# A change to a kernel

A Trainium2 kernel in Tile. Each change is traced through the code before it is run; then its result is given, and at the end why.

## The inputs

From the reference program:

~~~python
D_MODEL = 1024
BATCH = 1
SEQ = 512
DEPTH = 2
CHUNK = 64
N_EVEN = (DEPTH + 1) // 2
N_ODD = DEPTH // 2
EPS = 1e-6
POOL_WIDTH = D_MODEL // 2
POOL_WINDOWS = (2, 4, 8, 16)
POOL_N_GROUPS = len(POOL_WINDOWS)
POOL_GROUP = POOL_WIDTH // POOL_N_GROUPS
ATT_HEAD_DIM = 64
ATT_HEADS = (D_MODEL // 2) // ATT_HEAD_DIM
ATT_WIDTH = ATT_HEADS * ATT_HEAD_DIM
ATT_PREV_CHUNKS = 8
REL_CLIP = 256
MIX_IN = POOL_WIDTH + 3 * ATT_WIDTH
MIX_OUT = POOL_WIDTH + ATT_WIDTH
SSM_EXPAND = 2
SSM_D_INNER = SSM_EXPAND * D_MODEL
SSM_HEAD_DIM = 64
SSM_HEADS = SSM_D_INNER // SSM_HEAD_DIM
SSM_GROUPS = 8
SSM_HEADS_PER_GROUP = SSM_HEADS // SSM_GROUPS
SSM_D_STATE = 128
SSM_D_CONV = 4
SSM_CONV_DIM = SSM_D_INNER + 2 * SSM_GROUPS * SSM_D_STATE
SSM_IN = SSM_D_INNER + SSM_CONV_DIM + SSM_HEADS
DT_MIN = 0.001
DT_MAX = 0.1
MOE_GROUPS = 4
MOE_EXPERTS_PER_GROUP = 8
MOE_EXPERTS = MOE_GROUPS * MOE_EXPERTS_PER_GROUP
MOE_TOP_K = 2
MOE_D_FF = D_MODEL // 8
N_EVEN_2 = (DEPTH + 1) // 2
def setup_inputs(seed=0):
    out = dict(first_inputs(seed))
    for name, value in second_inputs(seed + 1).items():
        if name != "x":
            out[name + "_2"] = value
    return out
def setup_inputs(seed=0):
    import zlib
    import numpy as np
    out = dict(_drawn_inputs(seed))
    spreads = {}
    factors = {'pool_scale': 3.438,
     'rel_bias': 4.537,
     'ssm_conv_b': 5.634,
     'ssm_norm_w': 2.728,
     'moe_b_group': 6.864,
     'moe_b_expert': 6.677,
     'ev_q_norm_2': 8.0,
     'ev_k_norm_2': 8.0,
     'ev_v_norm_2': 3.865,
     'od_a_re_2': 64.0,
     'od_log_dt_2': 18.171,
     'od_b_re_2': 29.136,
     'od_b_im_2': 28.168,
     'od_c_re_2': 29.672,
     'od_c_im_2': 29.168,
     'ffn_conv_b_2': 3.437,
     'od_a_im_2': 6.325}
    for name, (base, spread) in spreads.items():
        noise = np.random.default_rng([zlib.crc32(name.encode()), seed]).standard_normal(out[name].shape)
        drawn = base * np.exp(spread * noise) if base else spread * noise
        out[name] = __import__('jax').numpy.asarray(drawn.astype(out[name].dtype))
    for name, factor in factors.items():
        out[name] = (out[name] * factor).astype(out[name].dtype)
    return out
~~~

## The kernel

This version passes the check below. Parts that the changes do not touch are left out, as marked.

~~~python
import math
from contextlib import ExitStack
import numpy as np
import concourse.bass as bass
import concourse.tile as tile
from concourse import mybir
F32 = mybir.dt.float32
F32R = mybir.dt.float32r
I32 = mybir.dt.int32
AF = mybir.ActivationFunctionType
ALU = mybir.AluOpType
PSUM = bass.MemoryType.PSUM
DRAM = bass.MemoryType.DRAM
ADD, MUL, SUB, MAX, MIN = ALU.add, ALU.mult, ALU.subtract, ALU.max, ALU.min
T = 512
EPS = 1e-6
# ... lines 17 to 33 left out
    at = 0
# ... lines 35 to 103 left out
def build(tc, A, out, dbg=None, upto=None, cap=CAP):
    with ExitStack() as ctx:
        _build(ctx, tc, A, out, dbg or {}, upto, cap)
def _build(ctx, tc, A, out, dbg, upto, cap):
    nc = tc.nc
    V, S, G, PE = nc.vector, nc.scalar, nc.gpsimd, nc.tensor
    def pool(stack, name, **kw):
        return stack.enter_context(tc.tile_pool(name=name, bufs=1, reuse_waits="tile", **kw))
    cp = pool(ctx, "const")
# ... lines 113 to 115 left out
    dp = pool(ctx, "dram", space=DRAM)
    def tl(p, shape, tag, bufs=1, dt=F32):
        return p.tile(list(shape), dt, name=tag, tag=tag, bufs=bufs)
    def f_(tag="f", bufs=8, n=T):
        return tl(fp, [128, n], tag, bufs)
    phase = {}
    def ps_(tag="ps", bufs=3):
        return tl(pp if tag in ("ps", "pm") else phase["px"], [128, T], tag, bufs)
    def dump(name, aps):
        if name in dbg:
            for c, ap in enumerate(aps):
                nc.sync.dma_start(dbg[name][c], ap)
    cols = tl(cp, A["cols"].shape, "cols")
    nc.scalar.dma_start(cols, A["cols"])
    def C(name, j=0, n=1):
        o = _COLS[name][0]
        return cols[:, o + j:o + j + n]
# ... lines 133 to 139 stand in the diff
    ident = tl(cp, [128, 128], "ident")
    V.tensor_scalar(ident, jp, 0.0, None, op0=ALU.is_equal)
    before = tl(cp, [128, 128], "before")
    V.tensor_scalar(before, jp, 0.0, None, op0=ALU.is_gt)
    upto_m = tl(cp, [128, 128], "upto_m")
    V.tensor_scalar(upto_m, jp, 0.0, None, op0=ALU.is_ge)
    cmask = tl(cp, [128, 128], "cmask")
    V.tensor_scalar(cmask, jp, 0.0, -1e30, op0=ALU.is_gt, op1=MUL)
    ones = tl(cp, [128, 128], "ones")
    V.memset(ones, 1.0)
    blk2 = tl(cp, [128, 2], "blk2")
# ... lines 151 to 153 left out
    def split(src, hi, lo, scale=None):
# ... lines 155 to 160 left out
    def hl(p, bufs, src=None, scale=None):
        hi = tl(p, [128, T], "hi", bufs, F32R)
        lo = tl(p, [128, T], "lo", bufs, F32R)
        if src is not None:
            split(src, hi, lo, scale)
        return hi, lo
# ... lines 167 to 173 left out
    def lin(src, acts, m=128, ps=None):
        if ps is None:
            ps = ps_()
        nk = len(acts)
        k = 0
        while k < nk:
            n = min(8, nk - k)
            wh, wl = wload(src[:, k * m:(k + n) * m], n * m)
            for j in range(n):
                h, l = acts[k + j]
                a, b = wh[:, j * m:(j + 1) * m], wl[:, j * m:(j + 1) * m]
                first, last = k + j == 0, k + j == nk - 1
                PE.matmul(ps[:m], a, h, start=first, stop=False)
                PE.matmul(ps[:m], a, l, start=False, stop=False)
                PE.matmul(ps[:m], b, h, start=False, stop=last)
            k += n
        return ps
    def newton(v, n, tag):
        i = tl(fp, [128, n], tag + "i", 2, I32)
        V.tensor_scalar(i, v.bitcast(I32), 1, None, op0=ALU.logical_shift_right)
# ... lines 194 to 200 stand in the diff
        return y
    def sumsq(srcs, scale=None):
        acc = f_("acc", 1)
        for c, x in enumerate(srcs):
            q = acc if c == 0 else f_()
            if scale is None:
                S.activation(q, x, AF.Square)
            else:
                S.activation(q, x, AF.Square, scale=scale[:, c:c + 1])
            if c:
                V.tensor_tensor(acc, acc, q, op=ADD)
        st = ps_("pm", 2)
        for i in range(4):
            PE.matmul(st[:, i:i + 1], acc[:, i * 128:(i + 1) * 128], ones[:, 0:1], start=True, stop=True)
        return st
    def rstd_of(st, n=1024.0, eps=EPS, w=4, tag="rs"):
        v = tl(fp, [128, w], tag + "v", 2)
        V.tensor_scalar(v, st[:, :w], 1.0 / n, eps, op0=MUL, op1=ADD)
        return newton(v, w, tag)
    def bcast(y, tag="rb", bufs=1, p_=None):
        p = ps_("pm", 2)
        for i in range(4):
            PE.transpose(p[:, i * 128:(i + 1) * 128], y[:, i:i + 1].to_broadcast([128, 128]), ident)
        if tag is None:
            return p
        r = tl(p_ or fp, [128, T], tag, bufs)
        S.activation(r, p, AF.Copy)
        return r
    cact = tl(cp, [128, 8], "cact")
# ... lines 230 to 236 stand in the diff
            if k == 0:
                eng.tensor_scalar(acc, w, cact[:, 0:1], 1.0, op0=MUL, op1=MUL)
            elif eng is V:
                V.scalar_tensor_tensor(acc, w, cact[:, k:k + 1], acc, op0=MUL, op1=ADD)
            else:
                G.tensor_scalar(w, w, cact[:, k:k + 1], 1.0, op0=MUL, op1=MUL)
                G.tensor_tensor(acc, acc, w, op=ADD)
            yield
        st = ps_("pm", 2)
        for j in range(8):
            PE.matmul(st[:, j:j + 1], acc[:, j * 128:(j + 1) * 128], ones[:, 0:1], start=True, stop=True)
        o = slice(seg * 8, seg * 8 + 8)
        V.tensor_tensor(mods[l][:, o], st[:, :8], C(f"ada_b{l}", seg * 8, 8), op=ADD)
        if seg in (1, 4):
            n = C(f"n1_{l}", 0, 8) if seg == 1 else C(f"n2_{l}", 0, 8)
            V.scalar_tensor_tensor(mods[l][:, o], mods[l][:, o], 1.0, n, op0=ADD, op1=MUL)
        yield
    def chain(*gens):
        for g in gens:
            yield from g
    def step(g, n=1):
        for _ in range(n):
            next(g, None)
    def drain(g):
        for _ in g:
            pass
    def mod(l, seg, c):
        return mods[l][:, seg * 8 + c:seg * 8 + c + 1]
    def norm_mod(l, p, bufs, rb=None):
        if rb is None:
            rb = bcast(rstd_of(sumsq(xs)))
        acts = []
# ... lines 269 to 277 left out
        V.scalar_tensor_tensor(xs[c], ps, mod(l, seg, c), xs[c], op0=MUL, op1=ADD)
# ... lines 279 to 283 left out
    def attend(ap, h, qT, kT, vt, bias, o):
        pb = 64 * (h % 2)
        pt = tl(ap, [128, 4, T], "PT", 1)
        for i in range(4):
            w = 128 * (i + 1)
            sp = ps_("pa", 2)
# ... lines 290 to 311 left out
    def mixer0(rb):
        with ExitStack() as st:
            phase["px"] = pool(st, "px0", space=PSUM)
            hp = op = pool(st, "h0")
            ap = pool(st, "mix0")
            acts = norm_mod(0, hp, 12, rb)
            adp = pool(st, "ada0")
            av = chain(*(ada(0, s, V, adp) for s in (2, 3, 4, 5)))
# ... lines 320 to 322 left out
            pw = tl(ap, [128, 4, 128], "pw")
# ... lines 324 to 329 left out
            for g in range(4):
# ... lines 331 to 345 left out
                ys.append(y)
                if g:
                    pooled(g - 1)
            for c in range(4):
                q = tl(ap, [128, T], "q", 2)
                S.activation(q, lin(A["w_mi"][4 + c], acts), AF.Copy, scale=0.125)
                k = tl(ap, [128, T], "k", 2)
                S.activation(k, lin(A["w_mi"][8 + c], acts), AF.Copy)
                if c == 0:
                    pooled(3)
                v = f_()
                S.activation(v, lin(A["w_mi"][12 + c], acts), AF.Copy)
                v_rows(v, vt, c)
# ... lines 359 to 368 stand in the diff
            zero = f_()
            V.memset(zero, 0.0)
            for i in range(16):
                nc.scalar.dma_start(yrows[(i // 2) * 128:(i // 2 + 1) * 128, (i % 2) * 512:(i % 2 + 1) * 512], zero)
            drain(ag)
            for n in range(8):
                step(av, 3)
                residual(0, 2, n, lin(A["w_mo"][n], mixed))
        dump("xm0", xs)
    slot_n = tl(cp, [128, 128], "slot_n")
    G.iota(slot_n, pattern=[[1, 128]], base=0, channel_multiplier=0, allow_small_or_imprecise_dtypes=True)
    desc = tl(cp, [128, 8], "desc")
    G.iota(desc, pattern=[[-1, 8]], base=8, channel_multiplier=0, allow_small_or_imprecise_dtypes=True)
    tok = tl(cp, [128, 4], "tok")
    G.iota(tok, pattern=[[128, 4]], base=1, channel_multiplier=1, allow_small_or_imprecise_dtypes=True)
    def moe(l, mp):
        with ExitStack() as st:
# ... lines 386 to 390 left out
            rb = bcast(rstd_of(sumsq(xs)))
# ... lines 392 to 475 left out
            mi = tl(ep, [128, 1], "mi", 1, I32)
# ... lines 477 to 485 left out
            for a in range(2):
                t = tl(ep, [128, 4], "wot", 2)
                V.tensor_tensor(t, wt[:, a], wv[:, a], op=SUB)
                t2 = tl(ep, [128, 4, 32], "rt", 2)
# ... lines 490 to 514 left out
            for e in range(32):
# ... lines 516 to 532 left out
                hp = ps_("pa", 2)
# ... lines 534 to 536 left out
                sg = tl(ep, [128, 128], "sg", 2)
# ... lines 538 to 602 left out
        V.tensor_scalar(d, a, 2.0, None, op0=ADD)
        V.reciprocal(d, d)
        V.tensor_tensor(a, a, d, op=MUL)
        V.tensor_tensor(d, a, a, op=MUL)
# ... lines 607 to 611 left out
        V.scalar_tensor_tensor(a, a, 2.0, q, op0=MUL, op1=MUL)
        return a
    def mixer1(upto):
        with ExitStack() as st:
            phase["px"] = pool(st, "px1", space=PSUM)
            hp = pool(st, "h1")
            op = pool(st, "o1")
            ap = pool(st, "mix1")
            acts = norm_mod(1, hp, 8)
# ... lines 621 to 660 left out
            for g in range(8):
# ... lines 662 to 665 left out
                X = [conv(2 * g + j, 4) for j in range(2)]
                bp = ps_("pm", 2)
# ... lines 668 to 686 left out
                for i in range(4):
# ... lines 688 to 698 left out
                    if i:
                        cs = tl(ap, [128, 4, 128], "cs", 1)
# ... lines 701 to 707 left out
                    if i < 3:
                        xe = tl(ap, [128, 4, 64], "xe", 1)
                        V.tensor_tensor(xe, xd[:, i], de[:, i][:, :, None].to_broadcast([128, 4, 64]), op=MUL)
                        sp = ps_("pa", 1)
# ... lines 712 to 721 left out
                for j in range(2):
# ... lines 723 to 727 left out
                    S.activation(t, zp, AF.Tanh, scale=0.5)
                    V.scalar_tensor_tensor(t, t, 1.0, zp, op0=ADD, op1=MUL)
                    V.tensor_tensor(y, y, t, op=MUL)
                    gs.append(y)
                rb = bcast(rstd_of(sumsq(gs), 256.0, 4 * EPS), None)
                for j in range(2):
                    V.scalar_tensor_tensor(gs[j], gs[j], C("snw", 2 * g + j), rb, op0=MUL, op1=MUL)
                    outs.append(hl(op, 10, gs[j]))
                step(ag, 5)
                if g % 4 == 3:
                    if g == 7:
                        drain(ag)
                    for n in range(8):
# ... lines 741 to 746 stand in the diff
            phase["px"] = pool(st, "px2", space=PSUM)
            hp = pool(st, "h2")
            ap = pool(st, "mix2")
            s1 = sumsq(xs)
            r1 = rstd_of(s1, tag="ra")
            acts, fw = [], []
            for c in range(8):
                V.tensor_scalar(xs[c], xs[c], C("fin", c), None, op0=MUL)
                acts.append(hl(hp, 12, xs[c], C("nm_0", c)))
            s2 = sumsq(xs)
            v2 = tl(fp, [128, 4], "v2")
            V.tensor_tensor(v2, r1, r1, op=MUL)
            V.tensor_tensor(v2, v2, s2[:, :4], op=MUL)
# ... lines 760 to 763 left out
            rb = bcast(r12, "rb2", 1, ap)
            for c in range(8):
                V.tensor_tensor(xs[c], xs[c], rb1, op=MUL)
            dump("xf", xs)
            fps = lin(A["w_et"], acts, m=8)
            with ExitStack() as s2:
                lp = pool(s2, "lse2")
                fg = tl(lp, [8, T], "fg")
                V.tensor_tensor(fg, fps[:8], rb[:8], op=MUL)
                V.tensor_scalar(fg, fg, C("bfg")[:8], None, op0=ADD)
                l1 = log1pexp(fg, 8, lp, "ls")
                V.scalar_tensor_tensor(fg, fg, 0.0, l1, op0=MIN, op1=SUB)
                on = tl(lp, [8, T], "on")
                V.memset(on, 1.0)
# ... lines 778 to 783 stand in the diff
            mixed = [None] * 8
            for c in range(4):
                qk = []
                st_ = ps_("pm", 2)
                for a in range(2):
                    t = tl(ap, [128, T], "qk", 3)
                    V.tensor_tensor(t, lin(A["w_ei"][8 + 4 * a + c], acts), rb, op=MUL)
                    q = f_()
# ... lines 792 to 795 left out
                    qk.append(t)
# ... lines 797 to 808 left out
                v = f_()
                V.tensor_tensor(v, lin(A["w_ei"][16 + c], acts), rb, op=MUL)
                v_rows(v, vt, c)
                o = ps_("po", 1)
                for h in (2 * c, 2 * c + 1):
                    b = tl(ap, [128, T], "bias", 2)
                    nc.scalar.dma_start(b, nck_d[h:h + 1].to_broadcast([128, T]))
                    bd = tl(ap, [128, 4, 128], "biasd", 2)
                    G.tensor_tensor(bd, b.rearrange("p (i t) -> p i t", i=4),
                                    cmask[:, None, :].to_broadcast([128, 4, 128]), op=ADD)
# ... lines 819 to 825 stand in the diff
            V.tensor_tensor(ws, ws, upto_m[:, None, :].to_broadcast([128, 4, 128]), op=MUL)
            bs = tl(ap, [128, 4, 128], "bs")
            nc.scalar.dma_start(bs, A["b_sp"].partition_broadcast(128))
            ys = []
            for g in range(4):
                v = f_()
                V.tensor_tensor(v, lin(A["w_ei"][4 + g], acts), rb, op=MUL)
                S.activation(v, v, AF.Gelu_apprx_tanh)
                p = ps_("pm", 2)
                for i in range(4):
                    PE.transpose(p[:, i * 128:(i + 1) * 128], v[:, i * 128:(i + 1) * 128], ident)
                s_ = tl(ap, [128, 4], "gs", 2)
                q = f_()
# ... lines 839 to 841 left out
                r = rstd_of(s_, 128.0, EPS, 4, "rg")
                vr = f_()
                V.tensor_tensor(vr.rearrange("p (i c) -> p i c", i=4), p.rearrange("p (i c) -> p i c", i=4),
                                r[:, :, None].to_broadcast([128, 4, 128]), op=MUL)
                u = f_()
                V.tensor_tensor(u, lin(A["w_ei"][g], acts), rb, op=MUL)
                S.activation(u, u, AF.Gelu_apprx_tanh)
                sv = ps_("pa", 2)
                for i in range(4):
                    PE.matmul(sv[:, i * 128:(i + 1) * 128], vr[:, i * 128:(i + 1) * 128], ws[:, g], start=True, stop=True)
                y = tl(ap, [128, T], "gy", 2)
                V.scalar_tensor_tensor(y.rearrange("p (i t) -> p i t", i=4), sv.rearrange("p (i t) -> p i t", i=4),
# ... lines 854 to 859 stand in the diff
        dump("b2m0", xs)
    def ffn(l):
        with ExitStack() as st:
            hp = pool(st, f"hf{l}")
            op = pool(st, f"of{l}")
            ap = pool(st, f"ff{l}")
            acts = [hl(hp, 8, xs[c], C(f"nf_{l}", c)) for c in range(8)]
            rb = bcast(rstd_of(sumsq(xs)))
# ... lines 868 to 882 left out
            for n in range(8):
                p = lin(A[f"w_fd{l}"][n], act)
                V.tensor_tensor(xs[n], xs[n], p, op=ADD)
        dump(f"b2f{l}", xs)
    def ple_proj(l, p):
        pt = tl(p, [128, 2, T], "pt")
        nc.scalar.dma_start(pt, A["p"][l])
        acts = [hl(p, 2, pt[:, k]) for k in range(2)]
        o = []
        for n in range(8):
            t = tl(p, [128, T], f"pp{n}")
            S.activation(t, lin(A[f"w_pp{l}"][n], acts), AF.Copy, scale=0.5)
            o.append(t)
        return o
# ... lines 897 to 904 stand in the diff
            rb = bcast(rstd_of(sumsq(xs)))
            for n in range(8):
                t = f_()
                V.tensor_tensor(t, lin(A[f"w_pg{l}"][n], acts), rb, op=MUL)
                S.activation(t, t, AF.Tanh, scale=0.5)
# ... lines 910 to 1170 stand in the diff
            if upto == "xm0":
                return
            moe(0, mp)
            if upto == "x0":
                return
        mixer1(upto)
        if upto == "xm1":
            return
        with ExitStack() as st:
# ... lines 1180 to 1198 left out
def kernel(**inputs):
# ... lines 1200 to 1203 left out
    for name, a in layout(inputs).items():
        arrays[f"in_{name}_dram"] = a
        aps[name] = nc.dram_tensor(f"in_{name}_dram", a.shape, mybir.dt.from_np(a.dtype), kind="ExternalInput").ap()
# ... lines 1207 to 1212 left out
~~~

## The check

Each version is built for the chip and then run in the instruction-level simulator with its race detector on. The run must end, and the outputs must be finite and agree with the reference within bounds. A version can fail by a data race, a semaphore race, a deadlock, NaN or inf, wrong values, a read of memory that it has not written, or a refusal by the build. The simulator fills memory that was never written with NaN and refuses most reads of bytes that still belong to an earlier tile. Tile gives a tile its slot at its first write; tiles of one tag take their slots in the order in which the code first writes them, while other ready work may be reordered; a deadlock over slots is found when the kernel is built. The race detector takes semaphore waits and drains, with what follows from them, as order. Queue order serves between TensorE's matmuls and transposes, except in the row-tile case below; on another engine it does not order a compute instruction's write after an earlier compute instruction's read, whatever the distance. It also counts as data races, when nothing orders them, two engines on one PSUM bank and 32-partition quadrant, reads included; two matmuls from different row tiles of one tiling mode into one bank and quadrant; and two Pool instructions in which different Q7 cores both read or both write the same 16 partitions, the cores being counted from each operand's start partition. A wait on an engine's compute instruction covers its earlier compute instructions. Most reads of SBUF or PSUM bytes last written under another tensor's name are refused, padding included.

## Change 1, to the kernel above

~~~diff
--- before.py
+++ after.py
@@ -133,7 +133,7 @@
     xs = []
     for c in range(8):
         x = tl(cp, [128, T], f"x{c}")
-        nc.scalar.dma_start(x, A["x"][:, c])
+        nc.sync.dma_start(x, A["x"][:, c])
         xs.append(x)
     jp = tl(cp, [128, 128], "jp", dt=I32)
     G.iota(jp, pattern=[[1, 128]], base=0, channel_multiplier=-1)
@@ -194,7 +194,7 @@
         y = tl(fp, [128, n], tag + "y", 2)
         V.tensor_scalar(y.bitcast(I32), i, -1.0, float(0x5f3759df), op0=MUL, op1=ADD)
         t = tl(fp, [128, n], tag + "t", 2)
-        for _ in range(4):
+        for _ in range(3):
             V.tensor_tensor(t, y, y, op=MUL)
             V.scalar_tensor_tensor(t, t, -0.5, v, op0=MUL, op1=MUL)
             V.scalar_tensor_tensor(y, t, 1.5, y, op0=ADD, op1=MUL)
@@ -230,7 +230,7 @@
     S.activation(cact, C("c", 0, 8), AF.Silu)
     mods = [tl(cp, [128, 48], f"mod{l}") for l in range(2)]
     def ada(l, seg, eng, p, bufs=2):
-        acc = tl(p, [128, 1024], "acc" + ("v" if eng is V else "g"))
+        acc = tl(p, [128, 1024], "acc" + ("v" if eng is V else "g"), bufs // 8 or 1)
         for k in range(8):
             w = tl(p, [128, 1024], "aw", bufs)
             nc.sync.dma_start(w, A["ada_w"][l, k * 128:(k + 1) * 128, seg * 1024:(seg + 1) * 1024])
@@ -359,10 +359,11 @@
                 o = ps_("po", 1)
                 for h in (2 * c, 2 * c + 1):
                     b = tl(ap, [128, T], "bias", 2)
-                    nc.scalar.dma_start(b, A["rel"][h])
+                    nc.scalar.dma_start(b[:, :448], A["rel"][h][:, :448])
+                    nc.scalar.dma_start(b[64:, 448:], A["rel"][h][64:, 448:])
                     V.memset(b[0:64, 448:512], -1e30)
                     attend(ap, h, q, k, vt, lambda i, b=b: [(0, 128 * (i + 1), b[:, 384 - 128 * i:])], o)
-                    step(av, 2)
+                    step(av, 4)
                     step(ag, 2)
                 mixed[4 + c] = hl(op, 12, o)
             dump("mixed", [m[0].bitcast(F32) for m in mixed])
@@ -741,6 +742,270 @@
                         residual(1, 2, n, lin(A["w_so"][n][:, 1024 * (g // 4):], outs))
                     outs = []
         dump("xm1", xs)
+    k_d = tl(dp, [64, 16, 240], "k_d")
+    t_d = tl(dp, [8, 16, 64, 128], "t_d")
+    w_d = tl(dp, [128, 32, 2, 128], "w_d")
+    v_d = tl(dp, [128, 32, 2, 128], "v_d")
+    tab_d = tl(dp, [128, 3, 32, 64], "tab_d")
+    u_d = tl(dp, [64, 16, 8, 64], "u_d")
+    y_d = tl(dp, [64, 16, 8, 64], "y_d")
+    def s5_setup(ap, E):
+        od = tl(ap, [128, 3, 32], "od")
+        nc.scalar.dma_start(od, A["od_s"])
+        lr, li = od[:, 0], od[:, 1]
+        def n_(tag, shape=(128, 32)):
+            return tl(ap, shape, tag)
+        def tt(o, a, b, op):
+            E.tensor_tensor(o, a, b, op=op)
+            return o
+        ki = tl(ap, [128, 32], "s_ki", 1, I32)
+        kf, q, q2 = n_("s_kf"), n_("s_q"), n_("s_q2")
+        def reduce(r, unit, parts):
+            V.tensor_scalar(ki, r, 1.0 / unit, None, op0=MUL)
+            V.tensor_copy(kf, ki)
+            for c in parts:
+                V.scalar_tensor_tensor(r, kf, -c, r, op0=MUL, op1=ADD)
+        def series(o, z, cs):
+            V.tensor_scalar(o, z, cs[-1], cs[-2], op0=MUL, op1=ADD)
+            for c in cs[-3::-1]:
+                V.tensor_tensor(o, o, z, op=MUL)
+                V.tensor_scalar(o, o, c, None, op0=ADD)
+        def exp_of(o, z):
+            V.tensor_scalar(z, z, -87.0, 88.0, op0=MAX, op1=MIN)
+            reduce(z, math.log(2.0), (0.693359375, -2.1219444e-4))
+            series(o, z, [1.0 / math.factorial(n) for n in range(11)])
+            V.tensor_scalar(ki, kf, 127.0, 8388608.0, op0=ADD, op1=MUL)
+            V.tensor_tensor(o, o, ki.bitcast(F32), op=MUL)
+        dt = n_("s_dt")
+        exp_of(dt, od[:, 2])
+        mag, ph = n_("s_mag"), n_("s_ph")
+        tt(ph, lr, dt, MUL)
+        exp_of(mag, ph)
+        tt(ph, li, dt, MUL)
+        reduce(ph, math.pi / 2, (1.5703125, 4.8351287841796875e-4, 3.139164786504813e-7))
+        sn, cn = n_("s_sn"), n_("s_cn")
+        tt(q2, ph, ph, MUL)
+        series(sn, q2, [(-1.0) ** n / math.factorial(2 * n + 1) for n in range(8)])
+        tt(sn, sn, ph, MUL)
+        series(cn, q2, [(-1.0) ** n / math.factorial(2 * n) for n in range(9)])
+        V.tensor_scalar(ki, ki, 3, None, op0=ALU.bitwise_and)
+        V.tensor_copy(kf, ki)
+        ec, es = n_("s_ec"), n_("s_es")
+        for e, n in ((ec, 0.0), (es, 1.0)):
+            V.tensor_scalar(e, kf, n, None, op0=ALU.is_equal)
+            V.tensor_scalar(q, kf, n + 2.0, None, op0=ALU.is_equal)
+            tt(e, e, q, SUB)
+        yield
+        pw = n_("s_pw", (128, 32, 9, 2))
+        uc, us = n_("s_uc"), n_("s_us")
+        tt(uc, cn, ec, MUL)
+        tt(q, sn, es, MUL)
+        tt(uc, uc, q, SUB)
+        tt(us, sn, ec, MUL)
+        tt(q, cn, es, MUL)
+        tt(us, us, q, ADD)
+        ar, ai = n_("s_ar"), n_("s_ai")
+        tt(ar, uc, mag, MUL)
+        tt(ai, us, mag, MUL)
+        den, t = n_("s_den"), n_("s_t")
+        tt(den, lr, lr, MUL)
+        tt(t, li, li, MUL)
+        tt(den, den, t, ADD)
+        V.reciprocal(den, den)
+        nr, cr, ci = n_("s_nr"), n_("s_cr"), n_("s_ci")
+        V.tensor_scalar(nr, ar, -1.0, None, op0=ADD)
+        tt(cr, nr, lr, MUL)
+        tt(t, ai, li, MUL)
+        tt(cr, cr, t, ADD)
+        tt(cr, cr, den, MUL)
+        tt(ci, ai, lr, MUL)
+        tt(t, nr, li, MUL)
+        tt(ci, ci, t, SUB)
+        tt(ci, ci, den, MUL)
+        V.memset(pw[:, :, 0, 0], 1.0)
+        V.memset(pw[:, :, 0, 1], 0.0)
+        for m in range(1, 9):
+            p0, p1 = pw[:, :, m - 1, 0], pw[:, :, m - 1, 1]
+            tt(pw[:, :, m, 0], p0, ar, MUL)
+            tt(t, p1, ai, MUL)
+            tt(pw[:, :, m, 0], pw[:, :, m, 0], t, SUB)
+            tt(pw[:, :, m, 1], p0, ai, MUL)
+            tt(t, p1, ar, MUL)
+            tt(pw[:, :, m, 1], pw[:, :, m, 1], t, ADD)
+        for _ in range(3):
+            tt(mag, mag, mag, MUL)
+            tt(q, us, us, MUL)
+            tt(us, uc, us, MUL)
+            tt(us, us, us, ADD)
+            tt(uc, uc, uc, MUL)
+            tt(uc, uc, q, SUB)
+        z = n_("s_z", (128, 112))
+        V.memset(z, 0.0)
+        for c in range(8):
+            nc.scalar.dma_start(k_d.rearrange("g c m -> (g c) m")[c * 128:(c + 1) * 128, 0:112], z)
+        yield
+        for q in range(8):
+            gq = slice(4 * q, 4 * q + 4)
+            om = tl(ap, [128, 4, 4, 16], "s_om", 2)
+            nc.scalar.dma_start(om, A["od_m"][:, :, gq])
+            x = tl(ap, [128, 4, 9, 16], "s_x")
+            def cmul(re, im, pr, pi_, mr, mi, x, neg=False):
+                tt(re, pr, mr, MUL)
+                tt(x, pi_, mi, MUL)
+                tt(re, re, x, SUB)
+                tt(im, pr, mi, MUL)
+                tt(x, pi_, mr, MUL)
+                if neg:
+                    V.scalar_tensor_tensor(im.rearrange("p a b c -> p (a b c)"), im.rearrange("p a b c -> p (a b c)"),
+                                           -1.0, x.rearrange("p a b c -> p (a b c)"), op0=MUL, op1=SUB)
+                else:
+                    tt(im, im, x, ADD)
+            def wide(a, shape):
+                return a[:, :, :, None].to_broadcast(shape)
+            bb = tl(ap, [128, 2, 4, 16], "s_bb", 2)
+            xb = tl(ap, [128, 4, 16], "s_xb")
+            csh = [128, 4, 16]
+            cmul(bb[:, 0], bb[:, 1], cr[:, gq, None].to_broadcast(csh), ci[:, gq, None].to_broadcast(csh),
+                 om[:, 0], om[:, 1], xb)
+            gsh, vsh = [128, 4, 8, 16], [128, 4, 9, 16]
+            gr, gi_ = tl(ap, gsh, "s_gr"), tl(ap, gsh, "s_gi")
+            cmul(gr, gi_, wide(pw[:, gq, 0:8, 0], gsh), wide(pw[:, gq, 0:8, 1], gsh),
+                 bb[:, 0, :, None, :].to_broadcast(gsh), bb[:, 1, :, None, :].to_broadcast(gsh), x[:, :, 0:8])
+            vr, vi = tl(ap, vsh, "s_vr"), tl(ap, vsh, "s_vi")
+            cmul(vr, vi, wide(pw[:, gq, :, 0], vsh), wide(pw[:, gq, :, 1], vsh),
+                 om[:, 2, :, None, :].to_broadcast(vsh), om[:, 3, :, None, :].to_broadcast(vsh), x, True)
+            for a, v in ((0, vr), (1, vi)):
+                nc.scalar.dma_start(v_d[:, gq, a].rearrange("p g (m c) -> p g m c", c=16), v[:, :, 1:9])
+            tb = tl(ap, [128, 3, 4, 64], "s_tab")
+            xt = x.rearrange("p a b c -> p (a b c)").rearrange("p (a c) -> p a c", a=4)
+            E.tensor_copy(tb[:, 0, :, 0], uc[:, gq])
+            E.tensor_copy(tb[:, 1, :, 0], us[:, gq])
+            for b in range(6):
+                n = 1 << b
+                sh = [128, 4, n]
+                cmul(tb[:, 0, :, n:2 * n], tb[:, 1, :, n:2 * n], tb[:, 0, :, n - 1:n].to_broadcast(sh),
+                     tb[:, 1, :, n - 1:n].to_broadcast(sh), tb[:, 0, :, 0:n], tb[:, 1, :, 0:n], xt[:, :, 0:n])
+            S.activation(tb[:, 2], mag[:, gq, None].to_broadcast([128, 4, 64]), AF.Copy)
+            E.memset(tb[:, 2, :, 0:1], 0.0)
+            nc.scalar.dma_start(tab_d[:, :, gq], tb)
+            yield
+            for h in range(2):
+                p = ps_("pm", 2)
+                for g in range(2):
+                    for a, m in ((0, gr), (1, gi_)):
+                        PE.transpose(p[:, (2 * g + a) * 128:(2 * g + a + 1) * 128],
+                                     m[:, 2 * h + g].rearrange("p l c -> p (l c)"), ident)
+                w = tl(ap, [128, 2, 2, 128], "s_w", 2)
+                S.activation(w.rearrange("p g a m -> p (g a m)"), p, AF.Copy)
+                g0 = 4 * q + 2 * h
+                for l in range(8):
+                    nc.scalar.dma_start(w_d[16 * (7 - l):16 * (7 - l) + 16, g0:g0 + 2], w[16 * l:16 * l + 16])
+            for ab in range(2):
+                pr = slice(64 * ab, 64 * ab + 64)
+                p = ps_("pm", 2)
+                for e in range(4):
+                    o = p[:16, e * 128:(e + 1) * 128]
+                    PE.matmul(o, bb[pr, 0, e], vr[pr, e, 0:8].rearrange("p m c -> p (m c)"), start=True, stop=False)
+                    PE.matmul(o, bb[pr, 1, e], vi[pr, e, 0:8].rearrange("p m c -> p (m c)"), start=False, stop=True)
+                k = tl(ap, [16, 4, 128], "s_k", 2)
+                S.activation(k.rearrange("p g m -> p (g m)"), p[:16], AF.Copy)
+                g0 = 8 * q + ab
+                nc.scalar.dma_start(k_d[g0:g0 + 7:2, :, 112:240].rearrange("g c m -> c g m"), k)
+            yield
+        for t in range(8):
+            nc.scalar.dma_start(t_d[t], k_d[:, :, 112 - 16 * t:240 - 16 * t].rearrange("g c m -> c g m"))
+    def mixer3():
+        with ExitStack() as st:
+            phase["px"] = pool(st, "px3", space=PSUM)
+            ap = pool(st, "mix3")
+            hp = pool(st, "h3")
+            bp = pool(st, "s5")
+            rb = bcast(rstd_of(sumsq(xs)))
+            us, U, acts = [], [], []
+            for c in range(8):
+                u = tl(ap, [128, 8, 64], f"u{c}")
+                V.scalar_tensor_tensor(u.rearrange("p t j -> p j t"), xs[c].rearrange("p (j t) -> p j t", t=8),
+                                       C("nm_1", c), rb.rearrange("p (j t) -> p j t", t=8), op0=MUL, op1=MUL)
+                nc.sync.dma_start(u_d[8 * c:8 * c + 8].rearrange("g c t j -> (g c) (t j)"), u.rearrange("p t j -> p (t j)"))
+                us.append(u)
+                if c % 2:
+                    q = c // 2
+                    x = tl(bp, [128, 16, 64], f"U{q}")
+                    for t in range(8):
+                        nc.sync.dma_start(x[16 * t:16 * t + 16], u_d[16 * q:16 * q + 16, :, t].rearrange("g c j -> c g j"))
+                    U.append(x)
+            def states(q):
+                w = tl(bp, [128, 8, 2, 128], "w5", 4)
+                nc.sync.dma_start(w, w_d[:, 8 * q:8 * q + 8])
+                tb = tl(bp, [128, 3, 8, 64], "tab", 2)
+                nc.sync.dma_start(tb, tab_d[:, :, 8 * q:8 * q + 8])
+                s = []
+                for a in range(2):
+                    p = ps_()
+                    for e in range(8):
+                        for ab in range(2):
+                            PE.matmul(p[64 * ab:64 * ab + 64, e * 64:e * 64 + 64], w[:, e, a, 64 * ab:64 * ab + 64],
+                                      U[q][:, 2 * e + ab], start=True, stop=True)
+                    s.append(p)
+                tr, ti, rr = (tb[:, i].rearrange("p g j -> p (g j)") for i in range(3))
+                X = tl(bp, [128, 2, 8, 64], "X", 2)
+                V.memset(X[:, :, :, 0:1], 0.0)
+                b, m = [], []
+                for a in range(2):
+                    b.append(tl(bp, [128, T], f"b{a}", 2))
+                    m.append(tl(bp, [128, T], f"m{a}", 1))
+                    V.tensor_tensor(b[a], s[a], tr, op=MUL)
+                    V.tensor_tensor(m[a], s[1 - a], ti, op=MUL)
+                    G.tensor_tensor(b[a], b[a], m[a], op=SUB if a else ADD)
+                    V.tensor_tensor_scan(b[a], rr, b[a], 0.0, op0=MUL, op1=ADD)
+                for a in range(2):
+                    o = X[:, a, :, 1:]
+                    v = [y.rearrange("p (g j) -> p g j", g=8)[:, :, :63] for y in (b[0], b[1], m[a])]
+                    V.tensor_tensor(o, v[a], tb[:, 0, :, :63], op=MUL)
+                    V.tensor_tensor(v[2], v[1 - a], tb[:, 1, :, :63], op=MUL)
+                    G.tensor_tensor(o, o, v[2], op=ADD if a else SUB)
+                return X
+            def outputs(q, X):
+                tm = tl(bp, [128, 16, 128], "w5", 4)
+                nc.sync.dma_start(tm, t_d[:, :, 16 * q:16 * q + 16].rearrange("t c g m -> (t c) g m"))
+                v = tl(bp, [128, 8, 2, 128], "w5", 4)
+                nc.sync.dma_start(v, v_d[:, 8 * q:8 * q + 8])
+                for ab in range(2):
+                    pr = slice(64 * ab, 64 * ab + 64)
+                    p = ps_("py", 2)
+                    for e in range(8):
+                        o = p[:, e * 64:e * 64 + 64]
+                        PE.matmul(o, tm[:, 2 * e + ab], U[q][:, 2 * e + ab], start=True, stop=False)
+                        for a in range(2):
+                            PE.matmul(o, v[pr, e, a], X[pr, a, e], start=False, stop=(a == 1))
+                    y = tl(bp, [128, T], "y5", 2)
+                    S.activation(y, p, AF.Copy)
+                    g0 = 16 * q + ab
+                    for t in range(8):
+                        nc.sync.dma_start(y_d[g0:g0 + 15:2, :, t].rearrange("g c j -> c g j"),
+                                          y[16 * t:16 * t + 16].rearrange("p (g j) -> p g j", g=8))
+                for c in (2 * q, 2 * q + 1):
+                    y = f_()
+                    nc.sync.dma_start(y, y_d[8 * c:8 * c + 8].rearrange("g c t j -> (g c) (t j)"))
+                    V.scalar_tensor_tensor(y, us[c].rearrange("p t j -> p (t j)"), C("sd", c), y, op0=MUL, op1=ADD)
+                    if "s5" in dbg:
+                        nc.sync.dma_start(dbg["s5"][c], y)
+                    S.activation(y, y, AF.Gelu_apprx_tanh)
+                    acts.append(hl(hp, 8, y))
+            X = [states(0)]
+            for q in range(4):
+                if q < 3:
+                    X.append(states(q + 1))
+                outputs(q, X[q])
+            for n in range(8):
+                pa = lin(A["w_gl"][n], acts)
+                pb = lin(A["w_gl"][8 + n], acts)
+                t = f_()
+                S.activation(t, pb, AF.Tanh, scale=0.5)
+                V.scalar_tensor_tensor(t, t, 1.0, pa, op0=ADD, op1=MUL)
+                xv = xs[n].rearrange("p (j t) -> p j t", t=8)
+                V.scalar_tensor_tensor(xv, t.rearrange("p (t j) -> p j t", t=8), 0.5, xv, op0=MUL, op1=ADD)
+        dump("b2m1", xs)
     nck_d = tl(dp, [8, T], "nck_d")
     def mixer2():
         with ExitStack() as st:
@@ -778,6 +1043,9 @@
                 cs = tl(lp, [8, T], "cs")
                 V.tensor_tensor_scan(cs, on, fg, 0.0, op0=MUL, op1=SUB)
                 nc.scalar.dma_start(nck_d, cs)
+            sp = pool(st, "s5set")
+            sg = s5_setup(sp, G)
+            step(sg, 2)
             vt = tl(ap, [128, 4, T], "vt")
             gk = tl(ap, [128, 1], "gk")
             V.scalar_tensor_tensor(gk, C("kg"), 0.125, C("qg"), op0=MUL, op1=MUL)
@@ -819,7 +1087,9 @@
                     def bias(i, b=b, bd=bd):
                         r = [(0, 128 * i, b[:, :128 * i])] if i else []
                         return r + [(128 * i, 128 * (i + 1), bd[:, i])]
+                    step(sg)
                     attend(ap, h, qk[0], qk[1], vt, bias, o)
+                    step(sg)
                 mixed[4 + c] = hl(hp, 12, o)
             ws = tl(ap, [128, 4, 128], "ws")
             nc.scalar.dma_start(ws, A["w_sp"])
@@ -854,6 +1124,7 @@
                                        C("vg", g), bs[:, g:g + 1].to_broadcast([128, 4, 128]), op0=MUL, op1=ADD)
                 V.tensor_tensor(y, y, u, op=MUL)
                 mixed[g] = hl(hp, 12, y)
+            drain(sg)
             for n in range(8):
                 p = lin(A["w_eo"][n], mixed)
                 V.tensor_tensor(xs[n], xs[n], p, op=ADD)
@@ -897,8 +1168,6 @@
     def ple(l):
         with ExitStack() as st:
             hp = pool(st, f"hp{l}")
-            if l == 0:
-                s5_setup(st, G)
             pr = ple_proj(l, hp)
             hq = pool(st, f"hq{l}")
             acts = [hl(hq, 8, xs[c]) for c in range(8)]
@@ -910,261 +1179,15 @@
                 V.scalar_tensor_tensor(t, t, 1.0, pr[n], op0=ADD, op1=MUL)
                 V.tensor_tensor(xs[n], xs[n], t, op=ADD)
         dump(f"b2p{l}", xs)
-    k_d = tl(dp, [64, 16, 240], "k_d")
-    t_d = tl(dp, [8, 16, 64, 128], "t_d")
-    w_d = tl(dp, [128, 32, 2, 128], "w_d")
-    v_d = tl(dp, [128, 32, 2, 128], "v_d")
-    u_d = tl(dp, [64, 16, 8, 64], "u_d")
-    y_d = tl(dp, [64, 16, 8, 64], "y_d")
-    a8 = tl(cp, [128, 2, 2, 32], "a8")
-    def s5_setup(st, E):
-        ap = pool(st, "s5set")
-        od = tl(ap, [128, 3, 32], "od")
-        nc.scalar.dma_start(od, A["od_s"])
-        om = tl(ap, [128, 4, 32, 16], "om")
-        nc.scalar.dma_start(om, A["od_m"])
-        lr, li = od[:, 0], od[:, 1]
-        def n_(tag, shape=(128, 32)):
-            return tl(ap, shape, tag)
-        def tt(o, a, b, op):
-            E.tensor_tensor(o, a, b, op=op)
-            return o
-        ki = tl(ap, [128, 32], "s_ki", 1, I32)
-        kf, q, q2 = n_("s_kf"), n_("s_q"), n_("s_q2")
-        def reduce(r, unit, parts):
-            V.tensor_scalar(ki, r, 1.0 / unit, None, op0=MUL)
-            V.tensor_copy(kf, ki)
-            for c in parts:
-                V.scalar_tensor_tensor(r, kf, -c, r, op0=MUL, op1=ADD)
-        def series(o, z, cs):
-            V.tensor_scalar(o, z, cs[-1], cs[-2], op0=MUL, op1=ADD)
-            for c in cs[-3::-1]:
-                V.tensor_tensor(o, o, z, op=MUL)
-                V.tensor_scalar(o, o, c, None, op0=ADD)
-        def exp_of(o, z):
-            V.tensor_scalar(z, z, -87.0, 88.0, op0=MAX, op1=MIN)
-            reduce(z, math.log(2.0), (0.693359375, -2.1219444e-4))
-            series(o, z, [1.0 / math.factorial(n) for n in range(11)])
-            V.tensor_scalar(ki, kf, 127.0, 8388608.0, op0=ADD, op1=MUL)
-            V.tensor_tensor(o, o, ki.bitcast(F32), op=MUL)
-        dt = n_("s_dt")
-        exp_of(dt, od[:, 2])
-        mag, ph = n_("s_mag"), n_("s_ph")
-        tt(ph, lr, dt, MUL)
-        exp_of(mag, ph)
-        tt(ph, li, dt, MUL)
-        reduce(ph, math.pi / 2, (1.5703125, 4.8351287841796875e-4, 3.139164786504813e-7))
-        sn, cn = n_("s_sn"), n_("s_cn")
-        tt(q2, ph, ph, MUL)
-        series(sn, q2, [(-1.0) ** n / math.factorial(2 * n + 1) for n in range(8)])
-        tt(sn, sn, ph, MUL)
-        series(cn, q2, [(-1.0) ** n / math.factorial(2 * n) for n in range(9)])
-        V.tensor_scalar(ki, ki, 3, None, op0=ALU.bitwise_and)
-        V.tensor_copy(kf, ki)
-        ec, es = n_("s_ec"), n_("s_es")
-        for e, n in ((ec, 0.0), (es, 1.0)):
-            V.tensor_scalar(e, kf, n, None, op0=ALU.is_equal)
-            V.tensor_scalar(q, kf, n + 2.0, None, op0=ALU.is_equal)
-            tt(e, e, q, SUB)
-        pw = n_("s_pw", (128, 32, 9, 2))
-        ar, ai = n_("s_ar"), n_("s_ai")
-        tt(ar, cn, ec, MUL)
-        tt(q, sn, es, MUL)
-        tt(ar, ar, q, SUB)
-        tt(ai, sn, ec, MUL)
-        tt(q, cn, es, MUL)
-        tt(ai, ai, q, ADD)
-        tt(ar, ar, mag, MUL)
-        tt(ai, ai, mag, MUL)
-        den, t = n_("s_den"), n_("s_t")
-        tt(den, lr, lr, MUL)
-        tt(t, li, li, MUL)
-        tt(den, den, t, ADD)
-        V.reciprocal(den, den)
-        nr, cr, ci = n_("s_nr"), n_("s_cr"), n_("s_ci")
-        V.tensor_scalar(nr, ar, -1.0, None, op0=ADD)
-        tt(cr, nr, lr, MUL)
-        tt(t, ai, li, MUL)
-        tt(cr, cr, t, ADD)
-        tt(cr, cr, den, MUL)
-        tt(ci, ai, lr, MUL)
-        tt(t, nr, li, MUL)
-        tt(ci, ci, t, SUB)
-        tt(ci, ci, den, MUL)
-        V.memset(pw[:, :, 0, 0], 1.0)
-        V.memset(pw[:, :, 0, 1], 0.0)
-        for m in range(1, 9):
-            p0, p1 = pw[:, :, m - 1, 0], pw[:, :, m - 1, 1]
-            tt(pw[:, :, m, 0], p0, ar, MUL)
-            tt(t, p1, ai, MUL)
-            tt(pw[:, :, m, 0], pw[:, :, m, 0], t, SUB)
-            tt(pw[:, :, m, 1], p0, ai, MUL)
-            tt(t, p1, ar, MUL)
-            tt(pw[:, :, m, 1], pw[:, :, m, 1], t, ADD)
-        V.tensor_copy(a8[:, 0], pw[:, :, 8, 0][:, None, :].to_broadcast([128, 2, 32]))
-        V.tensor_scalar(a8[:, 1, 0], pw[:, :, 8, 1], -1.0, None, op0=MUL)
-        V.tensor_copy(a8[:, 1, 1], pw[:, :, 8, 1])
-        bb = n_("s_bb", (128, 2, 32, 16))
-        tb = n_("s_tb", (128, 32, 16))
-        def b16(a):
-            return a[:, :, None].to_broadcast([128, 32, 16])
-        tt(bb[:, 0], om[:, 0], b16(cr), MUL)
-        tt(tb, om[:, 1], b16(ci), MUL)
-        tt(bb[:, 0], bb[:, 0], tb, SUB)
-        tt(bb[:, 1], om[:, 1], b16(cr), MUL)
-        tt(tb, om[:, 0], b16(ci), MUL)
-        tt(bb[:, 1], bb[:, 1], tb, ADD)
-        z = n_("s_z", (128, 112))
-        V.memset(z, 0.0)
-        for c in range(8):
-            nc.scalar.dma_start(k_d.rearrange("g c m -> (g c) m")[c * 128:(c + 1) * 128, 0:112], z)
-        for q in range(8):
-            gq = slice(4 * q, 4 * q + 4)
-            def cmul(re, im, pr, pi_, mr, mi, shape, neg):
-                x = tl(ap, shape, "s_x")
-                tt(re, pr, mr, MUL)
-                tt(x, pi_, mi, MUL)
-                tt(re, re, x, SUB)
-                tt(im, pr, mi, MUL)
-                tt(x, pi_, mr, MUL)
-                if neg:
-                    V.scalar_tensor_tensor(im.rearrange("p a b c -> p (a b c)"), im.rearrange("p a b c -> p (a b c)"),
-                                           -1.0, x.rearrange("p a b c -> p (a b c)"), op0=MUL, op1=SUB)
-                else:
-                    tt(im, im, x, ADD)
-            gsh, vsh = [128, 4, 8, 16], [128, 4, 9, 16]
-            gr, gi_ = tl(ap, gsh, "s_gr"), tl(ap, gsh, "s_gi")
-            cmul(gr, gi_, pw[:, gq, 0:8, 0][:, :, :, None].to_broadcast(gsh),
-                 pw[:, gq, 0:8, 1][:, :, :, None].to_broadcast(gsh),
-                 bb[:, 0, gq, None, :].to_broadcast(gsh), bb[:, 1, gq, None, :].to_broadcast(gsh), gsh, False)
-            vr, vi = tl(ap, vsh, "s_vr"), tl(ap, vsh, "s_vi")
-            cmul(vr, vi, pw[:, gq, :, 0][:, :, :, None].to_broadcast(vsh),
-                 pw[:, gq, :, 1][:, :, :, None].to_broadcast(vsh),
-                 om[:, 2, gq, None, :].to_broadcast(vsh), om[:, 3, gq, None, :].to_broadcast(vsh), vsh, True)
-            for a, v in ((0, vr), (1, vi)):
-                nc.scalar.dma_start(v_d[:, gq, a].rearrange("p g (m c) -> p g m c", c=16), v[:, :, 1:9])
-            for h in range(2):
-                p = ps_("pm", 2)
-                for g in range(2):
-                    for a, m in ((0, gr), (1, gi_)):
-                        PE.transpose(p[:, (2 * g + a) * 128:(2 * g + a + 1) * 128],
-                                     m[:, 2 * h + g].rearrange("p l c -> p (l c)"), ident)
-                w = tl(ap, [128, 2, 2, 128], "s_w", 2)
-                S.activation(w.rearrange("p g a m -> p (g a m)"), p, AF.Copy)
-                g0 = 4 * q + 2 * h
-                for l in range(8):
-                    nc.scalar.dma_start(w_d[16 * (7 - l):16 * (7 - l) + 16, g0:g0 + 2], w[16 * l:16 * l + 16])
-            for h in range(1):
-                for ab in range(2):
-                    pr = slice(64 * ab, 64 * ab + 64)
-                    p = ps_("pm", 2)
-                    for g in range(4):
-                        e = g
-                        o = p[:16, g * 128:(g + 1) * 128]
-                        PE.matmul(o, bb[pr, 0, 4 * q + e], vr[pr, e, 0:8].rearrange("p m c -> p (m c)"),
-                                  start=True, stop=False)
-                        PE.matmul(o, bb[pr, 1, 4 * q + e], vi[pr, e, 0:8].rearrange("p m c -> p (m c)"),
-                                  start=False, stop=True)
-                    k = tl(ap, [16, 4, 128], "s_k", 2)
-                    S.activation(k.rearrange("p g m -> p (g m)"), p[:16], AF.Copy)
-                    g0 = 8 * q + ab
-                    nc.scalar.dma_start(k_d[g0:g0 + 7:2, :, 112:240].rearrange("g c m -> c g m"), k)
-        for t in range(8):
-            nc.scalar.dma_start(t_d[t], k_d[:, :, 112 - 16 * t:240 - 16 * t].rearrange("g c m -> c g m"))
-    def mixer3():
-        with ExitStack() as st:
-            phase["px"] = pool(st, "px3", space=PSUM)
-            ap = pool(st, "mix3")
-            rb = bcast(rstd_of(sumsq(xs)))
-            us = []
-            for c in range(8):
-                u = tl(ap, [128, 8, 64], f"u{c}")
-                V.scalar_tensor_tensor(u.rearrange("p t j -> p j t"), xs[c].rearrange("p (j t) -> p j t", t=8),
-                                       C("nm_1", c), rb.rearrange("p (j t) -> p j t", t=8), op0=MUL, op1=MUL)
-                nc.sync.dma_start(u_d[8 * c:8 * c + 8].rearrange("g c t j -> (g c) (t j)"), u.rearrange("p t j -> p (t j)"))
-                us.append(u)
-            with ExitStack() as s2:
-                bp = pool(s2, "s5")
-                U = [tl(bp, [128, 32, 64], f"U{h}") for h in range(2)]
-                for h in range(2):
-                    for t in range(8):
-                        nc.sync.dma_start(U[h][16 * t:16 * t + 16],
-                                          u_d[32 * h:32 * h + 32, :, t].rearrange("g c j -> c g j"))
-                sb = tl(bp, [128, 64, 2, 32], "sb")
-                for q in range(4):
-                    w = tl(bp, [128, 8, 2, 128], "w5", 2)
-                    nc.sync.dma_start(w, w_d[:, 8 * q:8 * q + 8])
-                    for a in range(2):
-                        p = ps_()
-                        for e in range(8):
-                            for ab in range(2):
-                                g = 16 * q + 2 * e + ab
-                                PE.matmul(p[64 * ab:64 * ab + 64, e * 64:e * 64 + 64], w[:, e, a, 64 * ab:64 * ab + 64],
-                                          U[g // 32][:, g % 32], start=True, stop=True)
-                        o = sb[:, :, a, 8 * q:8 * q + 8].rearrange("p j g -> p g j")
-                        S.activation(o, p.rearrange("p (g j) -> p g j", g=8), AF.Copy)
-                X = tl(bp, [128, 64, 3, 32], "X")
-                V.memset(X[:, 0], 0.0)
-                for j in range(63):
-                    t1 = tl(bp, [128, 2, 32], "t1", 2)
-                    t2 = tl(bp, [128, 2, 32], "t2", 2)
-                    V.tensor_tensor(t1, X[:, j, 0:2], a8[:, 0], op=MUL)
-                    V.tensor_tensor(t2, X[:, j, 1:3], a8[:, 1], op=MUL)
-                    V.tensor_tensor(t1, t1, sb[:, j], op=ADD)
-                    V.tensor_tensor(X[:, j + 1, 0:2], t1, t2, op=ADD)
-                    V.tensor_copy(X[:, j + 1, 2], X[:, j + 1, 0])
-                y0 = []
-                for q in range(4):
-                    tm = tl(bp, [128, 16, 128], "t5", 2)
-                    nc.sync.dma_start(tm, t_d[:, :, 16 * q:16 * q + 16].rearrange("t c g m -> (t c) g m"))
-                    for ab in range(2):
-                        p = ps_()
-                        for e in range(8):
-                            g = 16 * q + 2 * e + ab
-                            PE.matmul(p[:, e * 64:e * 64 + 64], tm[:, 2 * e + ab], U[g // 32][:, g % 32], start=True, stop=True)
-                        y = tl(bp, [128, T], f"y5_{q}_{ab}")
-                        S.activation(y, p, AF.Copy)
-                        y0.append(y)
-                for q in range(4):
-                    v = tl(bp, [128, 8, 2, 128], "w5", 2)
-                    nc.sync.dma_start(v, v_d[:, 8 * q:8 * q + 8])
-                    for ab in range(2):
-                        pr = slice(64 * ab, 64 * ab + 64)
-                        p = ps_("py", 2)
-                        for e in range(8):
-                            for a in range(2):
-                                PE.matmul(p[:, e * 64:e * 64 + 64], v[pr, e, a], X[pr, :, a, 8 * q + e],
-                                          start=(a == 0), stop=(a == 1))
-                        y = y0[2 * q + ab]
-                        V.tensor_tensor(y, y, p, op=ADD)
-                        g0 = 16 * q + ab
-                        for t in range(8):
-                            nc.sync.dma_start(y_d[g0:g0 + 15:2, :, t].rearrange("g c j -> c g j"),
-                                              y[16 * t:16 * t + 16].rearrange("p (g j) -> p g j", g=8))
-            hp = pool(st, "h3")
-            acts = []
-            for c in range(8):
-                y = f_()
-                nc.sync.dma_start(y, y_d[8 * c:8 * c + 8].rearrange("g c t j -> (g c) (t j)"))
-                V.scalar_tensor_tensor(y, us[c].rearrange("p t j -> p (t j)"), C("sd", c), y, op0=MUL, op1=ADD)
-                if "s5" in dbg:
-                    nc.sync.dma_start(dbg["s5"][c], y)
-                S.activation(y, y, AF.Gelu_apprx_tanh)
-                acts.append(hl(hp, 8, y))
-            for n in range(8):
-                pa = lin(A["w_gl"][n], acts)
-                pb = lin(A["w_gl"][8 + n], acts)
-                t = f_()
-                S.activation(t, pb, AF.Tanh, scale=0.5)
-                V.scalar_tensor_tensor(t, t, 1.0, pa, op0=ADD, op1=MUL)
-                xv = xs[n].rearrange("p (j t) -> p j t", t=8)
-                V.scalar_tensor_tensor(xv, t.rearrange("p (t j) -> p j t", t=8), 0.5, xv, op0=MUL, op1=ADD)
-        dump("b2m1", xs)
     with ExitStack() as b1:
         with ExitStack() as st:
             p = pool(st, "ada")
             rb = bcast(rstd_of(sumsq(xs)))
-            drain(chain(ada(0, 1, V, p, 16), ada(0, 0, V, p, 16)))
+            a1, a0 = ada(0, 1, V, p, 16), ada(0, 0, V, p, 16)
+            step(a1, 8)
+            step(a0, 8)
+            drain(a1)
+            drain(a0)
         with ExitStack() as st:
             mp = pool(st, "moew")
             mixer0(rb)
~~~

### Trace

1. The hunks in order.
- H1: the `x{c}` loads move from `nc.scalar` to `nc.sync`.
- H2: `newton` runs 3 steps instead of 4.
- H3: `acc` in `ada` gets `bufs // 8 or 1` slots.
- H4: the `bias` load is split in two, and `step(av, 2)` becomes `step(av, 4)`.
- H5: `s5_setup` becomes a generator with per-`q` tiles `s_om`, `s_bb`, `s_x`, `s_xb`, `s_tab` and a new DRAM tile `tab_d`. `mixer3` replaces the 63-step loop by a scan, with tags `U{q}`, `w5` (4), `tab`, `X`, `b{a}`, `m{a}`, `y5`, and PSUM tags `ps`, `py`.
- H6 to H8: `mixer2` opens pool `s5set`, steps `sg` and drains it.
- H9: `ple(0)` loses its `s5_setup` call.
- H10: the old code and `a8` go; `a1` and `a0` are interleaved.

2. H1, H2. Both queues are HWDGE and the copy has no cast. The magic-constant seed is off by about 3.4e-2; each step gives 1.5·e²: 1.8e-3, 4.6e-6, 3e-11. Three steps reach fp32 precision.

3. H3, H10. With `bufs=16` there are 2 `accv` slots. `step(a1, 8)` runs k=0..7 on slot 0, `step(a0, 8)` on slot 1, and 16 `aw` tiles fill 16 slots. `drain(a1)` then reads its `acc` in the matmuls. Could a0's first write wait for a1's release? Two live tiles meet two slots, so no. For `bufs=2`, `2 // 8 or 1` is 1, and `av` is a chain, one `acc` at a time. Growth is 4 KiB per partition.

4. H4. The DMAs cover all rows of columns 0:448 and rows 64:128 of 448:512; `V.memset(b[0:64, 448:512], -1e30)` covers the rest. Every byte has one writer. `av` has 4×9 = 36 yields; 8 heads × 4 = 32 steps, then 8 × 3 more. Segment 2 finishes at step 9, before `residual(0, 2, n, ...)`; segment 5 finishes at step 36, inside the last loop. Surplus steps hit `next(g, None)`.

5. Yields of `sg`: 2 + 8×2 = 18. `step(sg, 2)` takes the two setup parts, 8 heads × 2 take the 16 others, and `drain(sg)` issues the `t_d` copies after all `k_d` writes. Head h: the first step builds tables for q=h, the second runs transposes and matmuls. The single-slot `s_gr`, `s_vr` of q are read in the second step, before q+1 writes them.

6. Does the generator starve tag `pm` (2 slots)? `st_ = ps_("pm", 2)` is taken per `c`; its readers stand in left-out lines 797 to 808, ahead of the head loop. Each of the four `pm` tiles in a step is written, then read at once by `S.activation`, so no cycle forms on the printed lines.

7. The `neg` branch of `cmul`. It rearranges `"p a b c -> p (a b c)"` and needs 4-D whole tiles. Only the third call passes `True`, with `vi` and the full `x`, both `[128,4,9,16]`. The second call writes `x[:, :, 0:8]` before reading it. `xt` is `[128,4,144]`, sliced to at most 32 columns, each written by `tt(x, pi_, mi, MUL)` first.

8. The table. After three squarings `uc + i·us` is e^{i8θ} and `mag` is |a|^8; `q = us²` is taken before `us` changes and `us = 2·uc·us` before `uc` changes. Let φ=8θ. Entry 0 holds e^{iφ}. For n=1, entry 1 = entry0·entry0 = e^{i2φ}. For n=4, entries 4..7 = entry3·entries 0..3, so entry j = e^{i(j+1)φ}. For n=32, entries 32..63 complete it. `tb[:, 2]` is written whole by ScalarE, then column 0 is zeroed; Tile orders the two writes of one tile. The name `q` is rebound by `for q in range(8)` only after its last use as a tile.

9. The scan. Old recurrence: X[j+1] = a8·X[j] + s[j], X[0]=0. New: b0 = s0·tr + s1·ti, b1 = s1·tr − s0·ti, which is s·e^{−i(j+1)φ}. The scan gives b[j] = r·b[j−1] + s[j]·e^{−i(j+1)φ}; the zero in column 0 resets it per group. Output: real = b0·tr − b1·ti, imaginary = b1·tr + b0·ti, so X[j+1] = Σ r^{j−k} e^{i(j−k)φ} s[k]. That matches. For j=62 the slice `:63` fills `X[..., 63]`; the memset fills column 0. In `v`, `v[a]` is `b[a]`, `v[1-a]` the other, `v[2]` is `m[a]`.

10. Precision. The unit phasor is raised to the power 512 in all; a modulus error near 1e-7 grows to about 5e-5. `mag` gives no inf for negative `lr`, and nothing divides by it. The bounds are not printed; the error is of the order of the old 63 products with `a8`.

11. Operands. `V.tensor_tensor(b[a], s[a], tr)` has one PSUM input, which the Trainium skill's page "PSUM — Partial Sum Buffer" allows. GpSimd instructions touch SBUF only, all from partition 0 over 128 partitions, so core k keeps partitions 16k..16k+15. The scan runs in place at equal addresses with both inputs at partition 0. Whether the builder takes an aliased scan, the Trainium skill does not say.

12. Indices. `U[q][:, 2e+ab]` is group 16q+2e+ab, as the old `g`; `w_d[:, 8q+e]` is its pair. `U[q]` loads after c=2q+1, when `u_d[16q:16q+16]` is fully written. `y_d[g0:g0+15:2]` gives 8 groups; both `ab` are stored before c=2q, 2q+1 read them.

13. Slots. `w5` first writes: w0, w1, tm0, v0, w2, tm1, v1, w3, and so on. w2 needs w0 released, whose matmuls come earlier; tm1 needs w1; v1 needs tm0. `X` (2): X2 needs X0 released by `outputs(0)`, traced before `states(2)`. `ps` (3): states(1)'s second tile waits for `s[0]` of states(0), read by earlier VectorE work. `m{a}` (1) frees at the end of each `states`. No cycle.

14. The `py` bank. Each `o` now gets a K=128 matmul with `start=True`, then two K=64 matmuls from partitions `pr`. Written-bits: e's `start` clears the bank's bits after e−1 has finished, then sets its own columns, so the next two add. Is there a row-tile conflict? The same page warns that different row tiles of one tiling mode collide in one bank. Within one `p` all K=64 matmuls share `pr`; `ab=1` takes a new `py` tile. The K=128 matmul is another tiling mode, so queue order serves. A reused `py` slot waits for the earlier tile's `S.activation`.

15. Space. Pool `s5`: U 16, w5 32, tab 12, X 8, b 8, m 4, y5 4 = 84 KiB, with `h3` 32 and `mix3` 16 now live together: 132 KiB. The old `s5` held U 16, sb 16, w5 16, X 24, t5 16, y5 16, t1/t2 1 = 105, plus 16 = 121. Growth is 11 KiB. In `mixer2`, `s5set` adds about 30 KiB (`s_pw` 2.3, `s_om` 2, four products 8.5, `s_x` 2.3, `s_tab` 3, `s_w` 4, `s_k` 4, small tiles 4) beside `h2` 48 and `mix2`. It opens after `lse2` closes. Pool `fp` and the weight buffers are left out, so no total can be formed.

16. Weighing. No printed line gives a certain fault. The open risks are SBUF space in `mixer2` and a refusal of an access pattern. The riskiest new access is the mix of K=128 and K=64 matmuls in one `py` bank, closed by `p = ps_("py", 2)` inside the `ab` loop. The forecast is a pass.

Verdict before the run: it passes the check (chance of passing: 62 in 100).

### Result

The version passed the check.

## Why change 1 passed

A near version failed with a data race:

~~~text
PsumBankConflict: PSUM bank conflict (core 0): PE WRITE(py_16929) and the earlier PE WRITE(py_16929) both use PSUM bank 5, partitions 0-31, and nothing orders them: the earlier instruction is PE instruction #7912 and engine PE is only synchronized with PE instructions through #7876. PSUM collision: two Tensor Engine matmuls from different row tiles (stationary operands at SBUF partitions 0 and 64, tiling mode 64x128) write the same PSUM bank quadrant (partitions 0-127 and 0-127) without ordering. The PE array runs different row tiles of one tiling mode concurrently; on trn2 this is NRT error 1004 (PSUM_COLLISION) at 4 or more fp32 columns per matmul and silently wrong sums at 1-2 columns.
[cut]
~~~

From that version to this one:

~~~diff
--- before.py
+++ after.py
@@ -971,19 +971,19 @@
                 v = tl(bp, [128, 8, 2, 128], "w5", 4)
                 nc.sync.dma_start(v, v_d[:, 8 * q:8 * q + 8])
-                for h in range(2):
+                for ab in range(2):
+                    pr = slice(64 * ab, 64 * ab + 64)
                     p = ps_("py", 2)
-                    for g in range(8):
-                        e, ab = 4 * h + g // 2, g % 2
-                        pr = slice(64 * ab, 64 * ab + 64)
-                        o = p[:, g * 64:g * 64 + 64]
-                        PE.matmul(o, tm[:, 8 * h + g], U[q][:, 8 * h + g], start=True, stop=False)
+                    for e in range(8):
+                        o = p[:, e * 64:e * 64 + 64]
+                        PE.matmul(o, tm[:, 2 * e + ab], U[q][:, 2 * e + ab], start=True, stop=False)
                         for a in range(2):
                             PE.matmul(o, v[pr, e, a], X[pr, a, e], start=False, stop=(a == 1))
                     y = tl(bp, [128, T], "y5", 2)
                     S.activation(y, p, AF.Copy)
-                    c = 2 * q + h
+                    g0 = 16 * q + ab
                     for t in range(8):
-                        nc.sync.dma_start(y_d[8 * c:8 * c + 8, :, t].rearrange("g c j -> c g j"),
+                        nc.sync.dma_start(y_d[g0:g0 + 15:2, :, t].rearrange("g c j -> c g j"),
                                           y[16 * t:16 * t + 16].rearrange("p (g j) -> p g j", g=8))
+                for c in (2 * q, 2 * q + 1):
                     y = f_()
                     nc.sync.dma_start(y, y_d[8 * c:8 * c + 8].rearrange("g c t j -> (g c) (t j)"))
~~~

The weakest place is the `py` accumulation in `outputs`. `PE.matmul(o, v[pr, e, a], X[pr, a, e], ...)` contracts over 64 partitions, starting at 0 or 64, so `ab` picks the PE row tile. The check, the message and the Trainium skill's page "PSUM — Partial Sum Buffer" agree on the rule: different row tiles of one tiling mode may not write one bank and quadrant on queue order alone.

In the near version `e, ab = 4 * h + g // 2, g % 2` flipped `pr` at every `g` inside one `py` tile, which fills one 2 KiB bank. The message reports that pattern: two writes to `py_16929`, bank 5, stationary operands at partitions 0 and 64, mode 64x128. The only 64-row matmuls that write a `py` tile are the `v[pr, e, a]` ones, so the pair is one of an even `g` and one of an odd `g`. Disjoint columns did not help, nor did the `tm` matmul between them.

The same matmul line stands in this version. Here `pr` is fixed by the outer `for ab in range(2):`, and `p = ps_("py", 2)` gives each `ab` its own tile; two live tiles never share a bank. A reused slot waits for the earlier `S.activation(y, p, AF.Copy)`. The groups of one tile are now strided, so `y_d[g0:g0 + 15:2]` stores them. On the chip: not run.

The trace in hindsight. Step 14 decided it: all 64-row matmuls of one `p` share `pr`, and the other `ab` takes a new tile. Step 16 names the right line, but the fault that line prevents is between two 64-row tiles, not the mix with the 128-row matmul. The trace skipped the same row-tile question for the `bb[pr, ...]` matmuls in `s5_setup`, where `p = ps_("pm", 2)` inside the `ab` loop closes it.

Step 6 rested on left-out readers of `st_`, step 10 on unprinted bounds, and step 15 formed no total. The pass settles these, the aliased scan of step 11 and the mixed tiling modes, for build and simulator only.

To carry over. When a change regroups matmuls whose operands are partition slices (starting at 0 and 64), check that all matmuls of one tiling mode writing one PSUM bank and quadrant share one start partition of the stationary operand, or that a wait or an explicit drain orders them; disjoint columns of the bank do not separate row tiles.
